# Conditioned block with chunked bidirectional scan, Fourier mixing and gated feed-forward

A Trainium2 kernel in Tile, and a series of changes to it. Each change is traced through the code, then its result is given.

The kernel runs a projection phase, a chunked scan in two directions with Fourier mixing beside it, and in `phase_d` a gated feed-forward over three blocks of 6, 6 and 5 token tiles. In the projections and the feed-forward each fp32 operand is split into a high and a low F32R part, and a product is three matmuls per contraction tile accumulated in one PSUM bank. In the feed-forward, `ffn_inputs` forms differences of the activation quarters once per block, and `gate_up` forms sums and differences of the weights for each of 22 column tiles, so that seven products in four banks replace eight. The tensor engine multiplies, the scalar engine makes most of the high parts and the activations, and the vector engine makes most of the sums and low parts. Tracked dependencies order the readers and writers, and a tile waits for a free slot of its tag at its first write.

## The inputs

The reference program's inputs, by name, type and shape:

~~~text
x_prompt: float32 [1, 128, 1024]
x_sample: float32 [1, 2048, 1024]
c: float32 [1, 1024]
state_dn_fwd: float32 [1, 1, 4, 128, 128]
state_dn_bwd: float32 [1, 1, 4, 128, 128]
c_ctx: float32 [1024]
w_ada: float32 [1, 1024, 6144]
b_ada: float32 [1, 6144]
g_mix: float32 [1, 1024]
w_in: float32 [1, 1024, 2576]
w_conv: float32 [1, 3, 1536]
a_log: float32 [1, 2, 4]
dt_bias: float32 [1, 2, 4]
g_o: float32 [1, 128]
w_fno: float32 [1, 4, 128, 128]
w_out: float32 [1, 1024, 1024]
g_ffn: float32 [1, 1024]
w_gu: float32 [1, 1024, 5632]
w_down: float32 [1, 2816, 1024]
g_final: float32 [1024]
~~~

## The kernel

This version passes the check below. Parts that the changes do not touch are left out, as marked.

~~~python
from collections import deque
from contextlib import ExitStack, contextmanager
from functools import partial
from itertools import chain
import numpy as np
import concourse.bass as bass
import concourse.tile as tile
from concourse import mybir
F32 = mybir.dt.float32
F32R = mybir.dt.float32r
I32 = mybir.dt.int32
AF = mybir.ActivationFunctionType
ALU = mybir.AluOpType
PSUM = bass.MemoryType.PSUM
DRAM = bass.MemoryType.DRAM
P = 128
D = 1024
KT = D // P
NS = 2048
NP = 128
N = NS + NP
NT = N // P
CH = 64
NC = N // CH
H = 4
DFF = 2816
FT = DFF // P
EPS = 1e-6
FW = 528
BLK = 256
BW = BLK + 2
ORDER = [0, 7, 1, 6, 2, 5, 3, 4]
BLOCKS = [[16, 8, 7, 9, 6, 10], [5, 11, 4, 12, 3, 13], [2, 14, 1, 15, 0]]
FFN_AT = {t: n * P for n, t in enumerate(sum(BLOCKS, []))}
M = 6 * P
HM = M // 2
CONSTS = {}
def _consts():
    parts = {"all": [], "gates": [], "fourier": []}
    def put(group, name, m):
        CONSTS[name] = (group, sum(x.shape[1] for x in parts[group]), m.shape[1])
        parts[group].append(np.asarray(m, np.float64).astype(np.float32))
# ... lines 43 to 58 left out
    put("all", "mask_f", np.tile(np.where(c[None, :] >= c[:, None], 0.0, -1e30), (2, 1)))
    put("all", "mask_b", np.tile(np.where(c[None, :] <= c[:, None], 0.0, -1e30), (2, 1)))
# ... lines 61 to 68 left out
    put("fourier", "row_32", np.tile(np.concatenate([np.cos(a32), -np.sin(a32)], 1) * s, (4, 1)))
# ... lines 70 to 73 left out
CONST_ARRAYS = _consts()
LANE_ID = np.tile(np.eye(CH, dtype=np.float32).reshape(1, 8, 1, 8, CH), (2, 1, 8, 1, 1)).reshape(P, 8, CH)
class K:
    def __init__(self, tc, A):
        self.tc, self.nc, self.A = tc, tc.nc, A
        self.pending = deque()
    def fill(self, us):
        while us > 0 and self.pending:
            try:
                us -= next(self.pending[0])
            except StopIteration:
                self.pending.popleft()
    def run(self, steps):
        for _ in steps:
            pass
    def c(self, name):
        group, at, w = CONSTS[name]
        return self.cst[group][:, at:at + w]
    def load_consts(self, pool, group):
        t = pool.tile([P, CONST_ARRAYS[group].shape[1]], F32, name="const_" + group, bufs=1)
        self.nc.sync.dma_start(t, self.A["const_" + group])
        self.cst[group] = t
    def pool(self, ctx, name, bufs=1, side=None, **kw):
        return ctx.enter_context(self.tc.tile_pool(name=name, bufs=bufs, side=side, reuse_waits="tile", **kw))
    def mm(self, out, lhsT, rhs, start=True, stop=True):
        self.nc.tensor.matmul(out, lhsT=lhsT, rhs=rhs, start=start, stop=stop)
    def tr(self, out, in_):
        self.nc.tensor.transpose(out=out, in_=in_, identity=self.c("ident")[:in_.shape[0], :in_.shape[0]])
    def tt(self, out, a, b, op, eng=None):
        (eng or self.nc.vector).tensor_tensor(out=out, in0=a, in1=b, op=op)
    def ts(self, out, a, s1, op0, s2=None, op1=None, eng=None):
        kw = {} if op1 is None else {"op1": op1}
        (eng or self.nc.vector).tensor_scalar(out=out, in0=a, scalar1=s1, scalar2=s2, op0=op0, **kw)
    def stt(self, out, a, s, b, op0, op1):
        self.nc.vector.scalar_tensor_tensor(out=out, in0=a, scalar=s, in1=b, op0=op0, op1=op1)
    def act(self, out, in_, f=AF.Copy, **kw):
        self.nc.scalar.activation(out=out, in_=in_, func=f, **kw)
    def bank(self, tag):
        return self.ps.tile([P, 512], F32, tag=tag, name=tag, bufs=self.banks[tag])
    def split(self, hi, lo, src, eng=None, copy=None):
        if copy:
            copy.tensor_copy(hi, src)
        else:
            self.act(hi, src)
        self.tt(lo, src, hi.bitcast(F32), ALU.subtract, eng=eng)
    def rsqrt(self, out, x):
        nh = self.neg_half
        if len(x.shape) == 3:
            nh = nh.unsqueeze(2)
        self.tt(out, x, nh.to_broadcast(list(x.shape)), ALU.pow, eng=self.nc.gpsimd)
    def rstd(self, x, junk):
        ss = self.small.tile([P, 1], F32, tag="ss", name="ss", bufs=4)
        self.act(junk, x, AF.Square, accum_out=ss)
        self.ts(ss, ss, 1.0 / D, ALU.mult, EPS, ALU.add, eng=self.nc.gpsimd)
        r = self.small.tile([P, 1], F32, tag="rstd", name="rstd", bufs=4)
        self.rsqrt(r, ss)
        return r
    def build(self):
        tc = self.tc
        with ExitStack() as ctx:
            self.const = self.pool(ctx, "const", side="left")
            self.small = self.pool(ctx, "small", 2, side="left")
            self.dram = ctx.enter_context(tc.tile_pool(name="dram", bufs=1, space=DRAM))
            self.setup()
            self.phase_c()
            with self.psum(4, 4, 0):
                self.phase_d()
    @contextmanager
    def psum(self, *banks):
        self.banks = dict(zip(("m", "acc", "tr"), banks))
        with self.tc.tile_pool(name="ps", bufs=2, space=PSUM, reuse_waits="tile") as self.ps:
            yield
    def setup(self):
        nc, A, const = self.nc, self.A, self.const
        self.cst = {}
        cond = const.tile([P, KT, 2], F32, name="cond")
        nc.sync.dma_start(cond, A["condT"])
        cs = const.tile([P, KT, 2], F32, name="cs")
        self.act(cs, cond, AF.Silu)
        self.cs4 = const.tile([P, KT, 4], F32R, name="cs4")
        self.cs2 = const.tile([P, KT, 4], F32R, name="cs2")
# ... lines 155 to 158 left out
        self.neg_half = const.tile([P, 1], F32, name="neg_half")
        nc.gpsimd.memset(self.neg_half, -0.5)
        self.b_ada = const.tile([P, 48], F32, name="b_ada")
        nc.sync.dma_start(self.b_ada, A["b_adaT"])
        self.gains = const.tile([P, 2, KT], F32, name="gains")
        nc.sync.dma_start(self.gains, A["gainsT"])
        self.mod_cols = const.tile([P, 2, 2, KT, 2], F32, name="mod_cols")
        self.g_o = const.tile([P, 1], F32, name="g_o")
        nc.sync.dma_start(self.g_o, A["g_o"])
        self.wconv = const.tile([P, 12, 3], F32, name="wconv")
# ... lines 169 to 186 left out
    def mod_part(self, part, tiles, bank, *engs):
        nc, A = self.nc, self.A
        v = self.small.tile([P, KT, 4], F32, tag="modv", name="modv", bufs=1)
        for a in range(0, D, 512):
# ... lines 191 to 202 left out
            row = self.stage.tile([4, 512], F32, tag="st", name="row")
# ... lines 204 to 211 left out
    def ada_tiles(self):
        while True:
            raw = self.stage.tile([P, 2, 512], F32, tag="st", name="w_raw")
            for _ in range(2):
                w = self.stage.tile([P, 2, 512], F32R, tag="ada", name="w_ada", bufs=2)
                yield w[:, 0], w[:, 1], raw
    def mod_columns(self, which, *source):
        a, b = self.mod_cols[:, which, 0], self.mod_cols[:, which, 1]
        for part, out in ((0, b), (1, a)):
            v, bias = yield from self.mod_part(which * 3 + part, *source)
            self.tt(out, v, bias, ALU.add)
        self.ts(a, a, 1.0, ALU.add)
        self.tt(a, a, self.gains[:, which].unsqueeze(2).to_broadcast([P, KT, 2]), ALU.mult)
    def load_split(self, hi, lo, src, width, raw_p, tag, *engs):
        raw = raw_p.tile([P, width], F32, tag=tag, name="w_raw")
        self.nc.sync.dma_start(raw, src)
        self.split(hi[:, :width], lo[:, :width], raw, *engs)
    def norm(self, x, which, work):
        h = work.tile([P, KT, P], F32, tag="h", name="h")
        rstd = self.rstd(x, h.rearrange("p k t -> p (k t)"))
        xn = work.tile([P, D], F32, tag="sq", name="xn")
        for g in range(2):
            sl = slice(g * 512, (g + 1) * 512)
            self.act(xn[:, sl], x[:, sl], AF.Copy, scale=rstd)
        return xn, h
# ... lines 237 to 252 left out
    def phase_c(self):
        with ExitStack() as self.c_ctx:
            self.inv_ctx = self.c_ctx.enter_context(ExitStack())
            with self.psum(3, 3, 2):
                self.phase_ab()
            with self.psum(4, 2, 2):
                self.scan1()
                self.scan2()
    def phase_ab(self):
        nc, A = self.nc, self.A
        with ExitStack() as left:
# ... lines 264 to 270 left out
            self.sets = [inv.tile([P, 2, 2, 4, 4, 2], F32, name=f"set{i}") for i in range(2)]
            self.setp = inv.tile([P, 2, 2, 2, 2], F32, name="setp")
# ... lines 273 to 279 left out
    def w_half(self, half):
        return [[self.wp.tile([P, 512], F32R, tag=f"w{half}{i}{k}", name="w_in") for k in range(KT)] for i in "hl"]
    def load_halves(self, w, col, *engs):
        for k in range(0, KT, 2):
            raw = self.stage.tile([P, 2, 512], F32, tag="st", name="w_raw")
            src = self.A["w_in"][k * P:(k + 2) * P, col:col + 512]
            self.nc.sync.dma_start(raw, src.rearrange("(k p) c -> p k c", p=P))
            for i in range(2):
                self.split(w[0][k + i], w[1][k + i], raw[:, i], *engs)
            yield
    def phase_a(self, wk):
        nc, A = self.nc, self.A
        self.ab = self.stage.tile([P, NT, 16], F32, name="ab", bufs=1)
        with ExitStack() as ctx:
            wp = self.pool(ctx, "wf", side="right")
            work = self.pool(ctx, "work_a", 2, side="right")
            def tiles():
                while True:
                    for hi, lo in zip(*self.w_half(0)):
                        yield hi, lo, self.hb.tile([P, 1, 512], F32, tag="hb", name="w_raw")
# ... lines 300 to 304 left out
            wh = [wp.tile([P, FW], F32R, name=f"wfh{k}") for k in range(KT)]
            wl = [wp.tile([P, FW], F32R, name=f"wfl{k}") for k in range(KT)]
# ... lines 307 to 311 left out
            for n, t in enumerate([16] + list(range(16))):
                rows = slice(t * P, (t + 1) * P)
                x = work.tile([P, D], F32, tag="x", name="x")
                nc.sync.dma_start(x, A["x"][rows])
                hi = work.tile([P, KT, P], F32R, tag="hi", name="hi")
                lo = work.tile([P, KT, P], F32R, tag="lo", name="lo")
# ... lines 318 to 320 left out
                f = work.tile([P, 512], F32, tag="f", name="f")
# ... lines 322 to 337 left out
    def gates(self):
        nc, A, const = self.nc, self.A, self.const
        W = [P, 2, 2, NC]
        self.beta = self.stage.tile(W, F32, name="beta", bufs=1)
        self.g = self.stage.tile(W, F32, name="g", bufs=1)
        self.eg = const.tile(W, F32, name="eg")
        self.egs = const.tile(W, F32, name="egs")
        self.ed = const.tile(W, F32, name="ed")
        self.gl = const.tile([P, 2, 2, 2, NC], F32, name="gl")
        self.nsr = const.tile(W, F32, name="nsr")
        self.qs = const.tile([P, 2, NC], F32, name="qs")
        with ExitStack() as ctx:
            wk = self.pool(ctx, "work_g", side="right")
            self.load_consts(wk, "gates")
            t4 = lambda name: wk.tile([P, 4, NC], F32, name=name)
            gsc = wk.tile([P, 4, 2, NT, 2], F32, name="gsc")
            dtb = wk.tile([P, 4], F32, name="dtb")
            ea = wk.tile([P, 4], F32, name="ea")
# ... lines 356 to 371 left out
            ab = wk.tile([P, 2, 4, NC], F32, name="ab_abs")
# ... lines 373 to 408 left out
            gr = wk.tile([half, 2, P], F32, name="gr")
# ... lines 410 to 418 left out
            dl = wk.tile([P, full], F32, name="dl")
            self.tt(dl, ps[:, 2 * full:3 * full], g, ALU.subtract)
            self.act(f1(self.ed), dl, AF.Exp)
    def load_h(self, n):
# ... lines 423 to 431 left out
        for k in range(KT):
            if n == 0:
                pair = []
                for l in range(2):
                    t = self.hb.tile([P, BW + NP], F32R, tag="hb", name="hb")
# ... lines 437 to 441 left out
            t = self.hb.tile([P, 2, BW], F32R, tag="hb", name="hb")
# ... lines 443 to 445 left out
    def project(self, tiles, width, w, col):
        ps = self.bank("acc")
        o = ps[:, :width]
        for k in range(KT):
            hi, lo = tiles[k][0][:, :width], tiles[k][1][:, :width]
            wh, wl = (x[k][:, col:col + P] for x in w)
            self.mm(o, wh, hi, start=(k == 0), stop=False)
            self.mm(o, wh, lo, start=False, stop=False)
            self.mm(o, wl, hi, start=False, stop=(k == KT - 1))
        return ps
    def conv_silu(self, pool, ps, segs, n, silu):
        w = self.wconv
        width = segs[-1][0] + segs[-1][1] + segs[-1][3]
        raw = pool.tile([P, BW + NP], F32, tag="conv", name="conv_in")
        ys = [pool.tile([P, BLK], F32, tag="y", name="y", bufs=3) for _ in segs]
# ... lines 461 to 469 left out
    def qk_pass(self, work, wq, wk, ahead):
        nc, sets, setp = self.nc, self.sets, self.setp
        late = deque()
        for n, b in enumerate(ORDER):
# ... lines 474 to 480 left out
            def outs(q, slot):
                kqs[q].extend(work.tile([P, 4, 4, CH], F32, tag="kq", name="kq", bufs=3)
                              for _ in groups[len(kqs[q]):])
                return [t[:, :g[1], slot] for g, t in zip(groups, kqs[q])]
            order = [(q, h2, which) for q in range(2) for h2 in range(2) for which in (1, 0)]
            if n == 7:
                order.sort(key=lambda x: -x[2])
            left = [4, 4]
            for i, (q, h2, which) in enumerate(order):
# ... lines 490 to 492 left out
                if dTs is None:
                    dTs = [self.decays(work, *g[:2]) for g in groups]
                    ssks = [work.tile([P, 2, 4], F32, tag="ssk", name="ssk", bufs=3) for _ in groups]
# ... lines 496 to 514 left out
        while late:
            late.popleft()()
        return ahead
    def decays(self, work, c0, m):
        nc = self.nc
        dT = work.tile([P, 2, 4, 2, CH], F32, tag="dT", name="dT")
# ... lines 521 to 523 left out
        for q in range(2):
            w = [P, m, 2, CH]
            self.tt(dT[:, q, :m], dT[:, q, :m],
                    self.g[:, :, q, c0:c0 + m].rearrange("p d c -> p c d").unsqueeze(3).to_broadcast(w), ALU.subtract)
            self.tt(dT[:, q, :m], dT[:, q, :m], mask.unsqueeze(1).to_broadcast(w), ALU.add)
        if m < 4:
            for q in range(2):
                self.act(dT[:, q, :m], dT[:, q, :m], AF.Exp)
        else:
            self.act(dT, dT, AF.Exp)
        return dT
    def pair_products(self, work, n, c0, m, kq, dT, q, ssk):
        nc = self.nc
        kc = work.tile([P, 4, 2, CH], F32, tag="kc", name="kc", bufs=1)
        self.act(kc[:, :m], kq[:, :m, ::3])
        sq = work.tile([P, 4, 4, CH], F32, tag="sq", name="sq", bufs=1)
# ... lines 540 to 546 left out
        la = work.tile([P, 2, 4, 2, CH], F32, tag="la", name="la", bufs=1)
# ... lines 548 to 558 left out
        kt = work.tile([P, 4, P], F32, tag="kt", name="kt", bufs=1)
# ... lines 560 to 568 left out
    def scales(self, work, c0, m, st, ssk):
        nc = self.nc
        k1 = work.tile([P, 2, 4], F32, tag="k1", name="k1")
        self.ts(k1[:, :, :m], ssk[:, :, :m], 1e-6, ALU.add)
        rk = work.tile([P, 2, 4], F32, tag="rk", name="rk")
        self.rsqrt(rk[:, :, :m], k1[:, :, :m])
        r2 = work.tile([P, 2, 4], F32, tag="r2", name="r2")
        nc.vector.reciprocal(out=r2[:, :, :m], in_=k1[:, :, :m])
        cs = slice(c0, c0 + m)
        for d in range(2):
            s0, s1 = (st[:, i, d].rearrange("p c q -> p q c") for i in range(2))
            self.tt(s0, self.beta[:, d, :, cs], r2[:, :, :m], ALU.mult)
            self.tt(s1, self.beta[:, d, :, cs], rk[:, :, :m], ALU.mult)
            self.stt(self.nsr[:, d, :, cs], self.eg[:, d, :, cs], -1.0, rk[:, :, :m], ALU.mult, ALU.mult)
    def rows_of(self, pool, cols, dst):
        m = cols.shape[1]
        ps = self.bank("m")
        self.tr(ps[:m, :P], cols)
        r = pool.tile([P, P], F32, tag="rows", name="rows")
        self.nc.vector.tensor_copy(r[:m], ps[:m, :P])
        self.nc.sync.dma_start(dst, r[:m])
    def inv_input(self, raw, sc):
        pool = self.inv
        lt = pool.tile([P, CH, CH], F32, tag="inv_b", name="inv_b")
        f, b = slice(0, CH), slice(CH, P)
        w = [CH, 16, CH]
        self.ts(sc[:, 0], sc[:, 0], -1.0, ALU.mult)
        for a in range(0, CH, 16):
            r = slice(a, a + 16)
            self.tt(lt[b, r], raw[b, :, r].rearrange("p a b -> p b a"), sc[b, 0, r].unsqueeze(2).to_broadcast(w), ALU.mult)
            self.tt(lt[f, r], raw[f, r], sc[f, 0].unsqueeze(1).to_broadcast(w), ALU.mult)
        return lt
    def invert(self, s):
        nc, pool, st = self.nc, self.inv, self.sets[s]
        self.rows_of(pool, st.rearrange("p s d n c q -> p (s d n c q)"), self.srow_d[s].rearrange("s u x -> (s u) x"))
        sc = pool.tile([P, 2, CH], F32, tag="inv_s", name="inv_s")
        nc.sync.dma_start(sc, self.srow_d[s].rearrange("s u (h i) -> (u h) s i", h=2))
        raw = pool.tile([P, CH, CH], F32, tag="inv_a", name="inv_a")
# ... lines 607 to 611 left out
        tmp = pool.tile([P, 1024], F32, tag="inv_m", name="inv_m")
# ... lines 613 to 620 left out
        out = pool.tile([P, CH, CH], F32, tag="inv_a", name="inv_o")
# ... lines 622 to 630 left out
    def invert_prompt(self):
# ... lines 632 to 634 left out
        sc = pool.tile([P, 2, CH], F32, tag="inv_s", name="inv_s")
        tb = pool.tile([P, 8], F32, tag="inv_tb", name="inv_tb")
        raw = pool.tile([P, CH, CH], F32, tag="inv_a", name="inv_a")
        tp = self.tp_d.rearrange("d c q h j i -> d (c q h) j i")
        for d in range(2):
            for g in range(8):
# ... lines 641 to 648 left out
        tmp = pool.tile([P, 1024], F32, tag="inv_m", name="inv_m")
# ... lines 650 to 659 left out
        out = pool.tile([P, 8 * CH], F32, tag="inv_b", name="inv_o")
# ... lines 661 to 663 left out
        for g in range(8):
            ls = slice(g * 8, g * 8 + 8)
            nc.sync.dma_start(tp[0, :, g * 8:(g + 1) * 8], out[ls].rearrange("p (a b) -> p a b", a=8))
            ls = slice(CH + g * 8, CH + g * 8 + 8)
            nc.sync.dma_start(tp[1, :, :, g * 8:(g + 1) * 8], out[ls].rearrange("p (a b) -> p a b", b=8))
        yield 1.0
    def v_pass(self, work, wv, wz, ahead):
        nc, A = self.nc, self.A
        late = deque()
        for n in [7] + list(range(7)):
# ... lines 674 to 677 left out
            groups = [(b * 4, 4, work.tile([P, 4, H, CH], F32, tag="vt", name="vt"))]
            if n == 0:
                groups.append((32, 2, work.tile([P, 2, H, CH], F32, tag="vtp", name="vtp", bufs=1)))
# ... lines 681 to 691 left out
            for t, off in toks:
                ps = self.bank("acc")
                for k in range(KT):
                    hi, lo = (x[:, off:off + P] for x in tiles[k])
                    wh, wl = wz[0][k], wz[1][k]
                    self.mm(ps, hi, wh, start=(k == 0), stop=False)
                    self.mm(ps, hi, wl, start=False, stop=False)
                    self.mm(ps, lo, wh, start=False, stop=(k == KT - 1))
                z = work.tile([P, 512], F32, tag="z", name="z")
                self.act(z, ps, AF.Silu)
# ... lines 702 to 709 left out
    def v_rows(self, work, c0, m, vt):
        nc = self.nc
        vs = work.tile([P, 4, 2, P], F32, tag="vs", name="vs")
        for q in range(2):
            pt = self.bank("tr")
            for c in range(m):
                self.tr(pt[:, c * P:(c + 1) * P], vt[:, c, 2 * q:2 * q + 2].rearrange("p s i -> p (s i)"))
            self.act(vs[:, :m, q], pt[:, :m * P].rearrange("p (c v) -> p c v", c=m))
        nc.gpsimd.dma_start(self.pk_d[c0:c0 + m, :, 512:768].rearrange("c p x -> p c x"),
                            vs[:, :m].rearrange("p c q v -> p c (q v)"))
    def beside(self, us):
        while us > 0 and self.others:
            try:
                cost = next(self.others[0])
            except StopIteration:
                self.others.popleft()
                continue
            if cost is None:
                break
            us -= cost
    def scan1(self):
# ... lines 731 to 737 left out
        self.e2 = oacc.tile([P, 2, NC], F32, name="e2")
        self.ts(self.e2, self.qs, P * EPS, ALU.mult, P * EPS * 1e-6, ALU.add)
        self.bd = {}
        for d in range(2):
            for kind, count, m in (("a", 3, 2), ("t", 2, 4), ("r", 2, 2)):
                for n in range(count):
                    t = self.bd[d, kind, n] = oacc.tile([P, m, P], F32, name=f"bd{d}{kind}{n}")
                    nc.gpsimd.memset(t, 0.0)
        self.states = {}
        for d in range(2):
            for h in range(H):
                st = self.states[d, h] = sp.tile([P, P], F32, tag=f"S{d}{h}", name="S")
                nc.gpsimd.memset(st, 0.0)
        self.steps([(s, 32 + s, 33 - s) for s in range(2)], (0.9, 0.9, 0.9))
        for d in range(2):
            for h in range(H):
                nc.sync.dma_start(A["s_out"][d, h], self.states[d, h])
                st = self.states[d, h] = sp.tile([P, P], F32, tag=f"S{d}{h}", name="S")
# ... lines 756 to 763 left out
    def scan2(self):
        self.wk = self.pool(self.c_ctx, "work_c", 2, side="right")
        self.ready = deque([16])
        self.others = deque([self.outputs()])
        for s in range(16, 32, 2):
            self.steps([(i, i, 31 - i) for i in (s, s + 1)], (4.0, 4.0, 4.0))
            self.ready.extend((s // 2, 15 - s // 2))
        self.ready.append(None)
        while self.others:
            self.beside(1e9)
    def steps(self, steps, us):
        for slot, *cs in steps:
            heads = [h for d, c in enumerate(cs) for h in self.chunk_step(d, c, slot)]
            for stage in range(3):
                for h in heads:
                    next(h, None)
                self.beside(us[stage])
            self.fill(8.0)
    def chunk_step(self, d, c, slot):
        nc, sp = self.nc, self.sc_p
        pk = sp.tile([P, 1024], F32, tag=f"pk{d}", name="pk")
# ... lines 785 to 797 left out
        kt = pk[:, 768:].rearrange("p (q k) -> p q k", q=2)
        first = c not in self.o_tiles
        if first:
            self.o_tiles[c] = self.oacc.tile([P, 2, P], F32, tag="o", name="o", bufs=34)
        o = self.o_tiles[c]
        lo, hi = slice(0, CH), slice(CH, P)
        def pair(q):
            s0, s1 = self.states[d, 2 * q], self.states[d, 2 * q + 1]
            ps = self.bank("m")
            b0, b1, bu, bo = (ps[:, i * P:(i + 1) * P] for i in range(4))
            self.mm(b0, kq[:, q, 0], s0)
            self.mm(b1, kq[:, q, 1], s1)
            r = sp.tile([P, P], F32, tag=f"r{d}{q}", name="r", bufs=1)
            sc = self.nsr[:, d, q, c:c + 1]
# ... lines 812 to 814 left out
            part = o[:, q] if first else sp.tile([P, P], F32, tag=f"o{d}{q}", name="o_part")
# ... lines 816 to 819 left out
            u = sp.tile([P, P], F32, tag=f"u{d}{q}", name="u", bufs=1)
# ... lines 821 to 827 left out
            for h2, (st, src) in enumerate(((s0, b0), (s1, b1))):
                new = sp.tile([P, P], F32, tag=f"S{d}{2 * q + h2}", name="S")
                self.stt(new, st, self.gl[:, h2, d, q, c:c + 1], src, ALU.mult, ALU.add)
                self.states[d, 2 * q + h2] = new
            self.tt(o[:, q], o[:, q], bo, ALU.add)
            if not first:
                self.tt(o[:, q], o[:, q], part, ALU.add, eng=nc.gpsimd)
        return [pair(q) for q in range(2)]
    def mod_gate(self, which, tiles, *source):
        v, bias = yield from self.mod_part(3 * which + 2, tiles, *source)
        gate = self.small.tile([P, 2, KT], F32, tag="gate", name="gate", bufs=1)
        self.tt(gate.rearrange("p r k -> p k r"), v, bias, ALU.add)
        pt = self.bank("tr")
        self.tr(pt[:2 * KT, :P], gate.rearrange("p r k -> p (r k)"))
        rows = self.stage.tile([2 * KT, P], F32, tag="st", name="gate_rows")
        self.act(rows, pt[:2 * KT, :P])
        self.nc.scalar.dma_start(self.gate_d[which].rearrange("r (k p) -> (r k) p", p=P), rows)
    def fourier(self, g, fc, sums):
        nc, A = self.nc, self.A
        gs = slice(g * P, (g + 1) * P)
        w = fc.tile([P, P], F32, tag="w", name="w_fno")
        nc.sync.dma_start(w, A["w_fno"][g])
        f = fc.tile([P, NT, P], F32, tag="f", name="f_g")
# ... lines 851 to 854 left out
        mixf = fp.tile([P, N], F32, tag="mixf", name="mixf")
# ... lines 856 to 859 left out
        cw = fp.tile([P, 4, P], F32, tag="cw", name="cw")
# ... lines 861 to 866 left out
        ab = fp.tile([P, 2, P], F32, tag="abp", name="abp")
        self.act(ab.rearrange("p s t -> p (s t)"), pp[:, 0:2 * P], AF.Copy, scale=(NP * P) ** -0.5)
        rc = fp.tile([P, 16, P], F32, tag="rc", name="rc")
# ... lines 870 to 876 left out
        po = self.bank("acc")
        self.mm(po[:, 0:P], cw[:, 0], ab[:, 0], start=True, stop=False)
        self.mm(po[:, 0:P], cw[:, 2], ab[:, 1], start=False, stop=True)
        self.act(mixf[:, NS:], po[:, 0:P])
        grid = mixf[:, :NS].rearrange("p (r c) -> p r c", c=CH)
        row_c, row_ns = self.c("row_c"), self.c("row_ns")
        for h in range(2):
            xy = [self.bank(sums) for _ in range(2)]
            old = []
            for n in range(9):
                for ps, u, v in old:
                    self.mm(ps, u, row_c, start=True, stop=False)
                    self.mm(ps, v, row_ns, start=False, stop=True)
                old = []
                if n < 8:
# ... lines 892 to 896 left out
            x, y = (fp.tile([P, 4, 32, 4], F32, tag=f"xy{i}", name="xy") for i in range(2))
# ... lines 898 to 902 left out
            for k in range(4):
                m, at = 4 - int(h == k == 0), 52 - 16 * h - k
                self.tt(grid[:, :, at:at + 4 * m - 3:4], x[:, :m, :, k].rearrange("p s r -> p r s"),
                        y[:, :m, :, k].rearrange("p s r -> p r s"), ALU.subtract)
            if h == 0:
                nc.vector.tensor_copy(grid[:, :, 0], x[:, 3, :, 0])
# ... lines 909 to 912 left out
        ps = self.bank("tr")
        self.mm(ps[:, :32], uv[:32, 0:P], row[:32, :32], start=True, stop=False)
        self.mm(ps[:, :32], uv[:32, P:], row[:32, 32:], start=False, stop=True)
        self.act(grid[:, :, 32], ps[:, :32])
        nc.scalar.dma_start(self.mixf_d[g], mixf)
    def fouriers(self):
        self.load_consts(self.fp, "fourier")
        for g in range(4):
            yield from self.fourier(g, self.fp, "acc")
    def channels(self, fp, cols, w):
        m = cols.shape[1]
        pu = self.bank("tr")
        self.mm(pu[:m, 0:256], cols, w)
        uv = fp.tile([P, 256], F32, tag="uv", name="uv", bufs=2)
        self.act(uv[:m], pu[:m, 0:256])
        return uv
    def load_wout(self, wo, raw):
        nc, A = self.nc, self.A
        self.woh = [wo.tile([P, D], F32R, name=f"woh{k}") for k in range(KT)]
        self.wol = [wo.tile([P, D], F32R, name=f"wol{k}") for k in range(KT)]
        for k in range(KT):
            w = raw.tile([P, D], F32, tag="wst", name="w_raw")
            nc.sync.dma_start(w, A["w_out"][k * P:(k + 1) * P])
            if k < H:
                self.act(self.woh[k], w, AF.Copy, scale=self.g_o)
                self.stt(self.wol[k], w, self.g_o, self.woh[k].bitcast(F32), ALU.mult, ALU.subtract)
            else:
                self.split(self.woh[k], self.wol[k], w)
        self.g1 = lambda r: self.gate1(wo, r)
    def gate1(self, wo, r):
        g = wo.tile([P, D], F32, tag="g1", name="g1")
        (self.nc.sync if r else self.nc.gpsimd).dma_start(g, self.gate_d[0, r].partition_broadcast(P))
        return g
    def outputs(self):
        g1, tail, ahead = self.g1(1), None, None
        while True:
            while not self.ready:
                yield None
            t = self.ready.popleft()
# ... lines 952 to 960 left out
            tmp = self.wk.tile([P, D], F32, tag="sq", name="gx")
            for i in range(2):
                sl = slice(i * 512, (i + 1) * 512)
                ps = self.bank("acc")
                for k in range(KT):
                    j = (k + H) % KT
                    self.mm(ps, mh[:, j], self.woh[j][:, sl], start=(k == 0), stop=False)
                    self.mm(ps, mh[:, j], self.wol[j][:, sl], start=False, stop=False)
                    self.mm(ps, ml[:, j], self.woh[j][:, sl], start=False, stop=(k == KT - 1))
                    yield 0.64
                    if i == 0 and k == 6 and tail:
                        tail()
                        tail = None
                        yield 1.7
                    if i == 1 and k == 0 and self.ready and self.ready[0] is not None:
                        ahead = self.mixed(self.ready[0])
                    if i == 1 and k == 5 and ahead:
                        ahead = ahead()
                        yield 0.9
                self.tt(tmp[:, sl], ps, g1[:, sl], ALU.mult)
                self.tt(x[:, sl], x[:, sl], tmp[:, sl], ALU.add)
            if t == 16:
                g1 = self.g1(0)
            rows = slice(t * P, (t + 1) * P)
            self.nc.scalar.dma_start(self.x1_d[rows], x)
            tail = partial(self.out_norm, t, *self.norm(x, 1, self.wk))
        tail()
    def out_norm(self, t, xn, h):
        self.norm_T(xn, h, 1, int(t == 16), None, None)
        at = FFN_AT[t]
        self.nc.scalar.dma_start(self.h2_d[:, :, at:at + P], h)
    def mixed(self, t):
        nc, A, wk = self.nc, self.A, self.wk
        rows = slice(t * P, (t + 1) * P)
        mh = wk.tile([P, KT, P], F32R, tag="mh", name="mh")
        ml = wk.tile([P, KT, P], F32R, tag="ml", name="ml")
        mf = wk.tile([P, 4, P], F32, tag="mf", name="mf", bufs=1)
        nc.sync.dma_start(mf, self.mixf_d[:, :, rows].rearrange("g p t -> p g t"))
        self.split(mh[:, 4:], ml[:, 4:], mf)
        x = wk.tile([P, D], F32, tag="x", name="x_c")
        nc.sync.dma_start(x, A["x"][rows])
        os = []
        for c2 in range(2):
            c = 2 * t + c2
            o = self.o_tiles.pop(c)
            z = wk.tile([P, 2, P], F32, tag="z", name="z_s")
            nc.sync.dma_start(z, self.z_d[:, c * CH:(c + 1) * CH].rearrange("h i q v -> h i (q v)"))
            ss = self.small.tile([P, 2], F32, tag="sso", name="sso")
            junk = wk.tile([P, P], F32, tag="junk", name="junk", bufs=1)
# ... lines 1010 to 1012 left out
            rw = self.small.tile([P, 2], F32, tag="rwo", name="rwo")
# ... lines 1014 to 1017 left out
        def make():
            pt = self.bank("tr")
            for c2, o in enumerate(os):
                for q in range(2):
                    self.tr(pt[:, q * 256 + c2 * P:q * 256 + (c2 + 1) * P], o[:, q])
            pv = pt.rearrange("p (q c h i) -> p q h c i", q=2, c=2, h=2)
            dh = mh[:, 0:4].rearrange("p (q h) (c i) -> p q h c i", h=2, c=2)
            dl = ml[:, 0:4].rearrange("p (q h) (c i) -> p q h c i", h=2, c=2)
            for h in range(2):
                self.act(dh[:, :, 1 - h], pv[:, :, h])
                self.tt(dl[:, :, 1 - h], pv[:, :, h], dh[:, :, 1 - h].bitcast(F32), ALU.subtract)
            return mh, ml, x
        return make
    def ffn_inputs(self, off, sub):
        nc = self.nc
        names = ("h11", "T1", "T2", "T3", "h21", "h22", "T4")
        out = {n: [self.hp.tile([P, 4, HM], F32R, tag=n + x, name="h2") for x in "hl"] for n in names}
        for c in range(4):
            r = []
            for k in (c, c + 4):
                t = self.st.tile([P, D], F32, tag="st", name="h2_raw")
                nc.sync.dma_start(t[:, :2 * sub], self.h2_d[:, k, off:off + 2 * sub])
                r.append(t)
            h11, h12 = r[0][:, :sub], r[0][:, sub:2 * sub]
            h21, h22 = r[1][:, :sub], r[1][:, sub:2 * sub]
            def put(name, src):
                hi, lo = out[name]
                self.split(hi[:, c, :sub], lo[:, c, :sub], src)
            def total(name, t, a, b):
                self.tt(t, a, b, ALU.subtract)
                put(name, t)
            s, s3 = (self.tp.tile([P, 512], F32, tag=n, name=n)[:, :sub] for n in ("S", "S3"))
            put("h11", h11)
            total("T1", s, h12, h11)
            total("T2", s, h22, s)
            total("T3", s3, h22, h12)
            total("T4", s, h21, s)
            put("h21", h21)
            put("h22", h22)
        return out
    def gate_up(self, j, h2, a, sub, tag):
        nc, A = self.nc, self.A
        raws = []
        for part in range(2):
            col = part * DFF + j * P
            raw = self.st.tile([P, KT, P], F32, tag="st", name="w_gu")
            nc.sync.dma_start(raw, A["w_gu"][:, col:col + P].rearrange("(k p) c -> p k c", p=P))
            flat = raw.rearrange("p k c -> p (k c)")
            raws.extend((flat[:, :512], flat[:, 512:]))
        g1, g2, u1, u2 = raws
        def product(ps, w, name, start=True):
            wh = self.wp.tile([P, 512], F32R, tag="wh", name="wh")
            wl = self.wp.tile([P, 512], F32R, tag="wl", name="wl")
            self.split(wh, wl, w)
            hh, hl = h2[name]
            o = ps[:, :sub]
            for k in range(4):
                ws = slice(k * P, (k + 1) * P)
                for i, (w_, h_) in enumerate(((wh, hh), (wh, hl), (wl, hh))):
                    nc.tensor.matmul(o, lhsT=w_[:, ws], rhs=h_[:, k, :sub], start=start and k == i == 0,
                                     stop=k == 3 and i == 2, skip_group_check=not start)
            return o
        x, y, z, q = (self.bank(tag) for _ in range(4))
        v, u = (self.tp.tile([P, HM], F32, tag=n, name=n)[:, :sub] for n in "VU")
        a1, a2 = a[:, :sub], a[:, sub:2 * sub]
        s, s3 = (self.tp.tile([P, 512], F32, tag=n, name=n) for n in ("S", "S3"))
        o = product(x, g1, "h11")
        self.act(v, o)
        self.tt(s, u2, u1, ALU.add)
        oq = product(q, s, "T1")
        self.tt(s, s, g1, ALU.subtract)
        o = product(y, s, "T2")
        self.tt(v, v, o, ALU.add)
        self.tt(s3, g1, u1, ALU.subtract)
        o = product(z, s3, "T3")
        self.tt(u, v, o, ALU.add)
        self.tt(u, u, oq, ALU.add)
        o = product(x, g2, "h21", start=False)
        self.act(a1, o, AF.Silu)
        self.tt(s, g2, s, ALU.subtract)
        o = product(q, s, "h22", start=False)
        self.tt(a2, v, o, ALU.add)
        self.act(a2, a2, AF.Silu)
        o = product(z, u2, "T4", start=False)
        self.tt(v, v, o, ALU.add)
        self.tt(a2, a2, u, ALU.mult)
        self.tt(a1, a1, v, ALU.mult)
    def phase_d(self):
        nc, A = self.nc, self.A
        with ExitStack() as ctx:
            st = self.st = self.pool(ctx, "stage_d", 3, side="left")
            wp = self.wp = self.pool(ctx, "ffn_w", 6, side="left")
            self.hp = self.pool(ctx, "ffn_h", side="left")
            self.tp = self.pool(ctx, "ffn_t", 2, side="left")
            up = self.pool(ctx, "ffn_a", side="left")
            off = 0
            for blk in BLOCKS:
                m = len(blk) * P
                sub = m // 2
                end = blk is BLOCKS[-1]
                h2 = self.ffn_inputs(off, sub)
                off += m
                acts = []
                for j in range(FT):
                    a = up.tile([P, M], F32, tag="a", name="a", bufs=FT)
                    self.gate_up(j, h2, a, sub, "m" if j % 2 else "acc")
                    acts.append(a)
                def room(name, dtype, *parts):
                    out = []
                    for x in parts:
                        t = self.hp.tile([P, 4, HM], dtype, tag=x, name=name).rearrange("p k t -> p (k t)")
                        w = M if name in ("ah", "al") else 512
                        out.extend(t[:, i * w:(i + 1) * w] for i in range(4 * HM // w))
                    return out
                ahs, als = room("ah", F32R, "h22h"), room("al", F32R, "h22l")
                tmps = room("gy", F32, "T4h", "T4l")
                xs_ = room("x_f", F32, "h21h")
                gs = self.hp.tile([P, 4, HM], F32, tag="h21l", name="gf").rearrange("p k t -> p (k t)")
                gf, g2 = gs[:, :D], gs[:, D:]
                nc.sync.dma_start(gf, A["g_final"].partition_broadcast(P))
                if end:
                    ehs, els = room("ah", F32R, "T1h", "T3h"), room("al", F32R, "T1l", "T3l")
                ss = self.small.tile([P, 2, 6], F32, tag="ssf", name="ssf", bufs=1)
                nx = 0
                for half in range(2):
                    cols = slice(half * 512, (half + 1) * 512)
                    pss = [self.bank("acc" if n % 2 else "m") for n in range(len(blk))]
                    last = 4 if half and end else 0
                    ends = []
                    for k in range(FT):
                        i = k - FT + last
                        ah, al = (ehs[i], els[i]) if i >= 0 else (ahs[k % 2], als[k % 2])
                        wh = wp.tile([P, 512], F32R, tag="wh", name="dh")
                        wl = wp.tile([P, 512], F32R, tag="wl", name="dl")
                        self.split(ah[:, :m], al[:, :m], acts[k][:, :m])
                        raw = st.tile([P, D], F32, tag="st", name="w_dn")
                        nc.sync.dma_start(raw[:, :512], A["w_down"][k * P:(k + 1) * P, cols])
                        self.split(wh, wl, raw[:, :512])
                        if i >= 0:
                            ends.append((ah, al, wh, wl))
                            continue
                        for n in range(len(blk)):
                            self.down(pss[n], n, ah, al, wh, wl, k)
                    g2r = None
                    for n, t in enumerate(blk):
                        for i, parts in enumerate(ends):
                            self.down(pss[n], n, *parts, FT - last + i)
                        r = int(t == 16)
                        if r != g2r:
                            g2r = r
                            nc.sync.dma_start(g2, self.gate_d[1, r, cols].partition_broadcast(P))
                        rows = slice(t * P, (t + 1) * P)
                        tmp = tmps[n]
                        self.tt(tmp, pss[n], g2, ALU.mult)
                        xs = []
                        for h in range(half + 1):
                            if last:
                                x = up.tile([P, M], F32, tag="a", name="x_f", bufs=FT)[:, :512]
# ... lines 1176 to 1186 left out
                        rstd = self.small.tile([P, 1], F32, tag="rstd", name="rstd", bufs=4)
# ... lines 1188 to 1193 left out
                        for h in range(2):
                            eng.dma_start(A["y"][rows, h * 512:(h + 1) * 512], xs[h])
    def down(self, ps, n, ah, al, wh, wl, k):
        ts = slice(n * P, (n + 1) * P)
        self.mm(ps, ah[:, ts], wh, start=(k == 0), stop=False)
        self.mm(ps, ah[:, ts], wl, start=False, stop=False)
        self.mm(ps, al[:, ts], wh, start=False, stop=(k == FT - 1))
OUTS = {"y": (N, D), "s_out": (2, H, P, P)}
def host_arrays(i):
    f = lambda a: np.ascontiguousarray(a)
    a = {k: np.asarray(v) for k, v in i.items()}
    return {
        "x": f(np.concatenate([a["x_sample"][0], a["x_prompt"][0]], 0)),
        "condT": f(np.stack([a["c"][0], a["c_ctx"]], 0).reshape(2, KT, P).transpose(2, 1, 0)),
# ... lines 1208 to 1224 left out
def kernel(**inputs):
    import concourse.bacc as bacc
    from concourse.bass_utils import run_bass_kernel_spmd
    arrays = host_arrays(inputs)
    nc = bacc.Bacc("TRN2", target_bir_lowering=False, num_devices=1)
    A = {k: nc.dram_tensor(k, v.shape, mybir.dt.from_np(v.dtype), kind="ExternalInput").ap() for k, v in arrays.items()}
    A |= {k: nc.dram_tensor(k, s, F32, kind="ExternalOutput").ap() for k, s in OUTS.items()}
    with tile.TileContext(nc, schedule_with_timeline_sim=True) as tc:
        K(tc, A).build()
    got = run_bass_kernel_spmd(nc, [arrays], core_ids=[0]).results[0]
    y, s = got["y"], got["s_out"]
    return (y[None, NS:], y[None, :NS], s[None, None, 0], s[None, None, 1])
~~~

## The check

Each version is built for the chip and then run in the instruction-level simulator with its race detector on. The run must end, and the outputs must be finite and agree with the reference within bounds. A version can fail by a data race (a PSUM bank conflict among them), a semaphore race, a deadlock, NaN or inf, wrong values, a read of memory that it has not written, or a refusal by the build. The simulator fills memory that was never written with NaN and refuses most reads of bytes that still belong to an earlier tile. Tile gives a tile its slot at its first write; tiles of one tag take their slots in the order in which the code first writes them, while other ready work may be reordered; a deadlock over slots is found when the kernel is built.

## Change 1, to the kernel above

~~~diff
--- before.py
+++ after.py
@@ -1043,15 +1043,16 @@
             def put(name, src):
                 hi, lo = out[name]
                 self.split(hi[:, c, :sub], lo[:, c, :sub], src)
-            def total(name, t, a, b):
-                self.tt(t, a, b, ALU.subtract)
-                put(name, t)
-            s, s3 = (self.tp.tile([P, 512], F32, tag=n, name=n)[:, :sub] for n in ("S", "S3"))
+            def total(name, a, b):
+                t = self.tp.tile([P, 512], F32, tag="S", name="T")
+                self.tt(t[:, :sub], a, b, ALU.subtract)
+                put(name, t[:, :sub])
+                return t[:, :sub]
             put("h11", h11)
-            total("T1", s, h12, h11)
-            total("T2", s, h22, s)
-            total("T3", s3, h22, h12)
-            total("T4", s, h21, s)
+            t1 = total("T1", h12, h11)
+            t2 = total("T2", h22, t1)
+            total("T3", h22, h12)
+            total("T4", h21, t2)
             put("h21", h21)
             put("h22", h22)
         return out
~~~

In `ffn_inputs` the four differences no longer share the tiles `S` and `S3`: `total` takes a new tile of tag `S` for each one and returns it, so that `T2` and `T4` read `t1` and `t2`. Two things are to be checked: whether the tile for `T4` can get one of the two `S` slots while `t2` is still read, and whether `t1` and `t2` keep their values until their last reads.

`self.tp` is opened with `bufs` 2, so tag `S` has two slots. For each `c` the first writes come in the order `T1`, `T2`, `T3`, `T4`. `t1` is read by the two instructions of `split` in `put` and by `total("T2", h22, t1)`, all in front of the `T3` line, so its slot goes to the tile for `T3`. That tile is read only by its own `put`, which needs nothing of `T4`. Its slot then goes to the tile for `T4`, while `t2` keeps the other one. Two live tiles meet two slots.

`total` writes `t` once, and no later line writes through the returned view. A slot passes on only when every reader of its tile has finished. So `t1` holds h12 minus h11 until the `T2` subtraction, and `t2` holds h22 minus `t1` until `total("T4", h21, t2)`. Each `gate_up` call takes a single `S` tile, so both slots come free for the next block.

Verdict: it passes the check.

Result: the version passed the check.

## Change 2, to the kernel above

This one passes the check and is taken as given; a later change starts from it.

~~~diff
--- before.py
+++ after.py
@@ -1030,7 +1030,7 @@
         return make
     def ffn_inputs(self, off, sub):
         nc = self.nc
-        names = ("h11", "T1", "T2", "T3", "h21", "h22", "T4")
+        names = ("h11", "T2", "T3", "T1", "h21", "h22", "T4")
         out = {n: [self.hp.tile([P, 4, HM], F32R, tag=n + x, name="h2") for x in "hl"] for n in names}
         for c in range(4):
             r = []
~~~

## Change 3, on top of change 1

~~~diff
--- before.py
+++ after.py
@@ -1030,7 +1030,7 @@
         return make
     def ffn_inputs(self, off, sub):
         nc = self.nc
-        names = ("h11", "T1", "T2", "T3", "h21", "h22", "T4")
+        names = ("h11", "T2", "T3", "T1", "h21", "h22", "T4")
         out = {n: [self.hp.tile([P, 4, HM], F32R, tag=n + x, name="h2") for x in "hl"] for n in names}
         for c in range(4):
             r = []
@@ -1066,6 +1066,10 @@
             flat = raw.rearrange("p k c -> p (k c)")
             raws.extend((flat[:, :512], flat[:, 512:]))
         g1, g2, u1, u2 = raws
+        def total(x, y, op):
+            t = self.tp.tile([P, 512], F32, tag="S", name="S")
+            self.tt(t, x, y, op)
+            return t
         def product(ps, w, name, start=True):
             wh = self.wp.tile([P, 512], F32R, tag="wh", name="wh")
             wl = self.wp.tile([P, 512], F32R, tag="wl", name="wl")
@@ -1074,29 +1078,26 @@
             o = ps[:, :sub]
             for k in range(4):
                 ws = slice(k * P, (k + 1) * P)
-                for i, (w_, h_) in enumerate(((wh, hh), (wh, hl), (wl, hh))):
-                    nc.tensor.matmul(o, lhsT=w_[:, ws], rhs=h_[:, k, :sub], start=start and k == i == 0,
-                                     stop=k == 3 and i == 2, skip_group_check=not start)
+                self.mm(o, wh[:, ws], hh[:, k, :sub], start=start and k == 0, stop=False)
+                self.mm(o, wh[:, ws], hl[:, k, :sub], start=False, stop=False)
+                self.mm(o, wl[:, ws], hh[:, k, :sub], start=False, stop=k == 3)
             return o
         x, y, z, q = (self.bank(tag) for _ in range(4))
         v, u = (self.tp.tile([P, HM], F32, tag=n, name=n)[:, :sub] for n in "VU")
         a1, a2 = a[:, :sub], a[:, sub:2 * sub]
-        s, s3 = (self.tp.tile([P, 512], F32, tag=n, name=n) for n in ("S", "S3"))
         o = product(x, g1, "h11")
         self.act(v, o)
-        self.tt(s, u2, u1, ALU.add)
-        oq = product(q, s, "T1")
-        self.tt(s, s, g1, ALU.subtract)
-        o = product(y, s, "T2")
+        s1 = total(u2, u1, ALU.add)
+        s2 = total(s1, g1, ALU.subtract)
+        o = product(y, s2, "T2")
         self.tt(v, v, o, ALU.add)
-        self.tt(s3, g1, u1, ALU.subtract)
-        o = product(z, s3, "T3")
+        o = product(z, total(g1, u1, ALU.subtract), "T3")
         self.tt(u, v, o, ALU.add)
-        self.tt(u, u, oq, ALU.add)
+        o = product(q, s1, "T1")
+        self.tt(u, u, o, ALU.add)
         o = product(x, g2, "h21", start=False)
         self.act(a1, o, AF.Silu)
-        self.tt(s, g2, s, ALU.subtract)
-        o = product(q, s, "h22", start=False)
+        o = product(q, total(g2, s2, ALU.subtract), "h22", start=False)
         self.tt(a2, v, o, ALU.add)
         self.act(a2, a2, AF.Silu)
         o = product(z, u2, "T4", start=False)
~~~

In `gate_up` each weight sum gets its own tile of tag `S`, the `T1` product moves behind `T3`, and `product` calls `self.mm` without `skip_group_check`; `names` is reordered. Two things are to be checked: whether the sum for `T3` can get an `S` slot given when `s1` and `s2` are last read, and whether `start=False` products are accepted on banks whose group has stopped.

In `gate_up`, `total` takes tiles of tag `S` from `self.tp`, which has 2 slots per tag. The first writes come in the order `s1`, `s2`, sum for `T3`, sum for `h22`. `s1` and `s2` fill both slots. The last read of `s1` is the `split` in `product(q, s1, "T1")`, and that of `s2` is `total(g2, s2, ALU.subtract)`. Both stand behind the `T3` sum.

The `split` for `T1` first writes the fourth `wh` of the call, and the third, for `T3`, must be written before it, although that tag has 6 slots. The third `wh` needs the `T3` sum, the sum needs an `S` slot, and the slot of `s1` waits for the `T1` split. The slot of `s2` waits for a line that writes the fourth `S` tile, behind the third. The circle is closed with 0 slots free.

`self.mm` also drops `skip_group_check`, so `h21` would continue a stopped group in `x` with the check on; no printed line shows whether the build refuses that. Its `wh` is the fifth, behind the circle, so this does not decide the result.

Verdict: it deadlocks.

Result: the version deadlocked.

~~~text
DeadlockException: Deadlock detected!
Tile x_f_17899 (needed by I-18483, InstDMACopy from kernel.py::1181) is waiting for a slot of tag 'h21h' of pool 'ffn_h' (bufs=1); all of that tag's slots are held by h2_14683.
Tile gf_17900 (needed by I-17901, InstDMACopy from kernel.py::1139) is waiting for a slot of tag 'h21l' of pool 'ffn_h' (bufs=1); all of that tag's slots are held by h2_14684.
Tile w_gu_14937 (needed by I-14938, InstDMACopy from kernel.py::1065) is waiting for a slot of tag 'st' of pool 'stage_d' (bufs=3); all of that tag's slots are held by w_gu_14794, w_gu_14796, w_gu_14935.
Tile S_14842 (needed by I-14843, InstTensorTensor from kernel.py::103) is waiting for a slot of tag 'S' (without tag= or offset=, a tile's tag is its name) of pool 'ffn_t' (bufs=2); all of that tag's slots are held by S_14821, S_14823.
[cut]
~~~

## Change 4, on top of change 2

~~~diff
--- before.py
+++ after.py
@@ -1065,6 +1065,10 @@
             flat = raw.rearrange("p k c -> p (k c)")
             raws.extend((flat[:, :512], flat[:, 512:]))
         g1, g2, u1, u2 = raws
+        def total(x, y, op):
+            t = self.tp.tile([P, 512], F32, tag="S", name="S")
+            self.tt(t, x, y, op)
+            return t
         def product(ps, w, name, start=True):
             wh = self.wp.tile([P, 512], F32R, tag="wh", name="wh")
             wl = self.wp.tile([P, 512], F32R, tag="wl", name="wl")
@@ -1073,29 +1077,26 @@
             o = ps[:, :sub]
             for k in range(4):
                 ws = slice(k * P, (k + 1) * P)
-                for i, (w_, h_) in enumerate(((wh, hh), (wh, hl), (wl, hh))):
-                    nc.tensor.matmul(o, lhsT=w_[:, ws], rhs=h_[:, k, :sub], start=start and k == i == 0,
-                                     stop=k == 3 and i == 2, skip_group_check=not start)
+                self.mm(o, wh[:, ws], hh[:, k, :sub], start=start and k == 0, stop=False)
+                self.mm(o, wh[:, ws], hl[:, k, :sub], start=False, stop=False)
+                self.mm(o, wl[:, ws], hh[:, k, :sub], start=False, stop=k == 3)
             return o
         x, y, z, q = (self.bank(tag) for _ in range(4))
         v, u = (self.tp.tile([P, HM], F32, tag=n, name=n)[:, :sub] for n in "VU")
         a1, a2 = a[:, :sub], a[:, sub:2 * sub]
-        s, s3 = (self.tp.tile([P, 512], F32, tag=n, name=n) for n in ("S", "S3"))
         o = product(x, g1, "h11")
         self.act(v, o)
-        self.tt(s, u2, u1, ALU.add)
-        oq = product(q, s, "T1")
-        self.tt(s, s, g1, ALU.subtract)
-        o = product(y, s, "T2")
+        s1 = total(u2, u1, ALU.add)
+        s2 = total(s1, g1, ALU.subtract)
+        o = product(y, s2, "T2")
         self.tt(v, v, o, ALU.add)
-        self.tt(s3, g1, u1, ALU.subtract)
-        o = product(z, s3, "T3")
+        o = product(z, total(g1, u1, ALU.subtract), "T3")
         self.tt(u, v, o, ALU.add)
-        self.tt(u, u, oq, ALU.add)
+        o = product(q, s1, "T1")
+        self.tt(u, u, o, ALU.add)
         o = product(x, g2, "h21", start=False)
         self.act(a1, o, AF.Silu)
-        self.tt(s, g2, s, ALU.subtract)
-        o = product(q, s, "h22", start=False)
+        o = product(q, total(g2, s2, ALU.subtract), "h22", start=False)
         self.tt(a2, v, o, ALU.add)
         self.act(a2, a2, AF.Silu)
         o = product(z, u2, "T4", start=False)
~~~

In `gate_up` `product` now issues its matmuls through `self.mm`, without `skip_group_check`, the `T1` product follows `T3`, and a new `total` gives each weight sum a tile of tag `S`. Two things are to be checked: whether the second products into `x`, `q` and `z` are accepted and accumulate, and whether the two `S` slots suffice for the order in which sums and `wh` tiles are first written.

The first product into `x` ends with `stop=k == 3`, and `product(x, g2, "h21", start=False)` continues in that bank. The version it starts from waived the group check there with `skip_group_check=not start`; `self.mm` does not, and no printed line shows whether the build then refuses to continue a stopped group. A chip would add: the Trainium skill's page "PSUM — Partial Sum Buffer" says that `last_mm` has no observable effect. This does not decide the result, since the `wh` for `h21` is the fifth of the call and lies behind a deadlock.

Tag `S` has 2 slots, and `s1` and `s2` take both. The third `S` tile is the sum for `T3`. `s1` is read until the `split` in `product(q, s1, "T1")`, which first writes the fourth `wh`. The third `wh`, for `T3`, has to be written before it, and needs the sum that waits for the slot. `s2` is read until `total(g2, s2, ALU.subtract)`, which writes the fourth `S` tile, behind the third. Neither slot can come free, so the build deadlocks.

Verdict: it deadlocks.

Result: the version deadlocked.

~~~text
DeadlockException: Deadlock detected!
Tile x_f_17891 (needed by I-18475, InstDMACopy from kernel.py::1180) is waiting for a slot of tag 'h21h' of pool 'ffn_h' (bufs=1); all of that tag's slots are held by h2_14683.
Tile gf_17892 (needed by I-17893, InstDMACopy from kernel.py::1138) is waiting for a slot of tag 'h21l' of pool 'ffn_h' (bufs=1); all of that tag's slots are held by h2_14684.
Tile w_gu_14929 (needed by I-14930, InstDMACopy from kernel.py::1064) is waiting for a slot of tag 'st' of pool 'stage_d' (bufs=3); all of that tag's slots are held by w_gu_14786, w_gu_14788, w_gu_14927.
Tile S_14834 (needed by I-14835, InstTensorTensor from kernel.py::103) is waiting for a slot of tag 'S' (without tag= or offset=, a tile's tag is its name) of pool 'ffn_t' (bufs=2); all of that tag's slots are held by S_14813, S_14815.
[cut]
~~~
